# A change to a kernel

A Trainium2 kernel in raw Bass. Each change is traced through the code before it is run; then its result is given, and at the end why.

## The inputs

From the reference program:

~~~python
D_MODEL = 1024
BATCH = 1
SEQ = 256
DEPTH = 1
HEAD_DIM = 64
N_DIFF_HEADS = D_MODEL // 2 // (2 * HEAD_DIM)
DIFF_WIDTH = N_DIFF_HEADS * 2 * HEAD_DIM
N_DIL_HEADS = D_MODEL // 2 // HEAD_DIM
DIL_WIDTH = N_DIL_HEADS * HEAD_DIM
MIX_WIDTH = DIFF_WIDTH + DIL_WIDTH
DIL_PATTERNS = ((128, 1), (512, 4), (2048, 16))
N_BUCKETS = 32
REL_MAX_DIST = 1024
Q_BLOCK = 128
N_EXPERTS = 16
EC_K = 2
D_FF = 256 * ((8 * D_MODEL // 3 + 255) // 256)
NORM_EPS = 1e-6
SUBLN_EPS = 1e-5
NEG = -1e30
DEPTH_2 = 2
GRID_W = 64
CTX_LEN = 256
N_MIXERS = 3
ROPE_THETA = 10000.0
LN_EPS = 1e-5
RMS_EPS = 1e-6
D_FF_2 = 4 * D_MODEL
MLA_HEADS = 8
MLA_Q_RANK = 512
MLA_KV_RANK = 256
MLA_NOPE = 128
MLA_ROPE = 64
MLA_V = 128
NA_HEADS = 16
NA_HEAD_DIM = D_MODEL // NA_HEADS
NA_WIN_ROWS = 8
NA_WIN_COLS = 16
GQA_HEAD_DIM = 128
GQA_Q_HEADS = D_MODEL // GQA_HEAD_DIM
GQA_KV_HEADS = GQA_Q_HEADS // 4
GQA_GROUP = GQA_Q_HEADS // GQA_KV_HEADS
_drawn_inputs = setup_inputs
def setup_inputs(seed=0):
    out = dict(first_inputs(seed))
    for name, value in second_inputs(seed + 1).items():
        if name != "x":
            out[name + "_2"] = value
    return out
def setup_inputs(seed=0):
    import zlib
    import numpy as np
    out = dict(_drawn_inputs(seed))
    spreads = {}
    factors = {'lam_q1': 3.134,
     'lam_q2': 8.0,
     'subln_g': 4.225,
     'norm2_g': 3.586,
     'norm_f_g': 2.85,
     'mla_q_norm_2': 8.0,
     'mla_kv_norm_2': 8.0,
     'na_b_qkv_2': 8.0,
     'na_rpb_2': 8.0}
    for name, (base, spread) in spreads.items():
        noise = np.random.default_rng([zlib.crc32(name.encode()), seed]).standard_normal(out[name].shape)
        drawn = base * np.exp(spread * noise) if base else spread * noise
        out[name] = __import__('jax').numpy.asarray(drawn.astype(out[name].dtype))
    for name, factor in factors.items():
        out[name] = (out[name] * factor).astype(out[name].dtype)
    return out
~~~

## The kernel

This version passes the check below. Parts that the changes do not touch are left out, as marked.

~~~python
from contextlib import ExitStack
import numpy as np
import concourse.bass as bass
from concourse import mybir
F32 = mybir.dt.float32
ALU = mybir.AluOpType
ACT = mybir.ActivationFunctionType
AX = mybir.AxisListType
P = 128
D = 1024
KC = D // P
S = 256
NT = S // P
# ... lines 14 to 18 left out
CAP = 2 * S // N_EXPERTS
# ... lines 20 to 27 left out
ALPHA = 4.0 ** 0.25
NEG = -1e30
SLOTS, SLOT = 8, 3072
# ... lines 31 to 64 left out
        self.sem, self.names, self.done = sem, list(names), 0
# ... lines 66 to 71 left out
class Count:
    def __init__(self, sem):
        self.sem, self.n = sem, 0
    def take(self, k):
        self.n += k
        return self.n - k
# ... lines 78 to 80 left out
def build(nc, A):
    ctx = ExitStack()
    with nc.Block(no_gpsimd_drain=True) as block, ctx:
        def sem(name):
            return ctx.enter_context(nc.semaphore(name))
        def sb(name, shape, on=None):
            return (on or ctx).enter_context(nc.sbuf_tensor(name, [P] + list(shape), F32))
        ps = ctx.enter_context(nc.psum_tensor("ps", [P, 8, 512], F32))
        ring = sb("ring", [SLOTS, SLOT])
# ... lines 90 to 96 left out
        kTc = sb("kTc", [KC, S])
        kpeTc = sb("kpeTc", [S])
        vac = sb("vac", [NT, D])
# ... lines 100 to 103 left out
        slot_loaded = [sem(f"slot{i}_loaded") for i in range(SLOTS)]
        job_done = Count(sem("job_done"))
        job_act = Count(sem("job_act_evac"))
        job_dve = Count(sem("job_dve_evac"))
        score_done = Count(sem("score_done"))
        max_done = Count(sem("max_done"))
        exp_done = Count(sem("exp_done"))
        probT_done = Count(sem("probT_done"))
        probT_sb = Count(sem("probT_sb"))
        pv_done = Count(sem("pv_done"))
        out_done = Count(sem("out_done"))
        ada_done = Count(sem("ada_done"))
        mlp_used = Count(sem("mlp_piece_used"))
        turned_sums = Count(sem("mlp_turned_sums"))
        weight_sums = Count(sem("mlp_weight_sums"))
# ... lines 119 to 124 stand in the diff
        arrival = {}
        fed = [0]
        def plan(src, cols):
            n = len(pieces)
            pieces.append((src, cols))
            loads[n % SLOTS] += 1
            arrival[n] = 16 * loads[n % SLOTS]
            return n
        class Loop:
            def __init__(self, srcs, turns):
                assert len(srcs) % SLOTS == 0
                self.srcs, self.turns, self.n0, self.used = srcs, turns, len(pieces), {}
                for i in range(len(srcs) * turns):
                    if i < SLOTS:
                        plan(*srcs[i](0))
                    else:
                        loads[len(pieces) % SLOTS] += 1
                        arrival[len(pieces)] = 16 * loads[len(pieces) % SLOTS]
                        pieces.append(None)
            def arrived(self, pe, m, i):
                pe.wait_ge(slot_loaded[(self.n0 + i) % SLOTS], m * (16 * len(self.srcs) // SLOTS) + arrival[self.n0 + i])
                return self.n0 + i
            def uses(self, i, s, value, per_turn):
                self.used[i] = (s, value, per_turn)
            def end(self):
                n = len(self.srcs)
                for i in range(n - SLOTS, n):
                    s, value, per = self.used[i]
                    released[self.n0 + n * (self.turns - 1) + i] = (s, value + (self.turns - 1) * per)
            def feed(self, sp):
                assert fed[0] == self.n0 + SLOTS, (fed[0], self.n0)
                n = len(self.srcs)
                def load(m, i, after, turn):
                    s, value, per = self.used[after]
                    src, cols = self.srcs[i](m)
                    dst = slot(self.n0 + i, cols)
# ... lines 161 to 163 left out
                    sp.dma_start(dst, src).then_inc(slot_loaded[(self.n0 + i) % SLOTS], 16)
# ... lines 165 to 172 left out
        def slot(n, cols):
            return ring[:, n % SLOTS, 0:cols]
        def feed(sp, limit=None):
            while fed[0] < len(pieces) and (limit is None or fed[0] < limit):
# ... lines 177 to 179 left out
                if n >= SLOTS:
                    sp.wait_ge(*released[n - SLOTS])
# ... lines 182 to 185 left out
                sp.dma_start(dst, src).then_inc(slot_loaded[n % SLOTS], 16)
                fed[0] += 1
        def arrived(pe, n):
            pe.wait_ge(slot_loaded[n % SLOTS], arrival[n])
        class Run:
# ... lines 191 to 199 left out
            def out_of(self, eng, i):
                j = self.jobs[i]
                s = job_act if j.on == "act" else job_dve
                eng.wait_ge(s.sem, self.first[j.on] + self.pos[i])
            def finished(self, eng):
                for on, s in (("act", job_act), ("dve", job_dve)):
                    if self.count[on]:
                        eng.wait_ge(s.sem, self.first[on] + self.count[on])
            def pe(self, pe, lo=0, hi=None):
                seen = set()
                for i, j in list(enumerate(self.jobs))[lo:hi]:
# ... lines 211 to 222 left out
                    for piece in j.last_of:
                        released[piece] = (job_done.sem, self.base + i + 1)
# ... lines 225 to 230 left out
        class Pass(Run):
# ... lines 232 to 234 left out
            def part(self, i):
                w = 512 // self.per
                return ps[:, self.banks[i // self.per], w * (i % self.per):w * (i % self.per) + w]
            def pe(self, pe, free=None, beside=None, lo=0, hi=None):
                depth = len(self.jobs[0].mms)
                for k in range(depth)[lo:hi]:
# ... lines 241 to 252 left out
                    if self.used is not None:
                        if k < depth - 1:
                            last.then_inc(self.used, 1)
                            released[piece] = (self.used, k + 1)
                        else:
                            released[piece] = (job_done.sem, self.base + len(self.jobs))
            def ev(self, eng, on):
                for i, j in enumerate(self.jobs):
                    if j.on == on:
                        eng.wait_ge(job_done.sem, self.base + (i // self.per + 1) * self.per)
                        j.evac(self.part(i)).then_inc((job_act if on == "act" else job_dve).sem, 1)
# ... lines 264 to 305 left out
        class Attention:
# ... lines 307 to 319 left out
            def pe_units(self, pe):
                def scores(u):
                    if u >= 2:
                        pe.wait_ge(exp_done.sem, self.b["e"] + u - 1)
                    for lo, hi, lhsT, rhs, start, stop in self.units[u]["scores"]:
                        last = nc.tensor.matmul(ps[:, self.bank + u % 2, lo:hi], lhsT, rhs, start=start, stop=stop,
                                                skip_group_check=True)
# ... lines 327 to 382 left out
            def dve_units(self, dve, own, tally):
# ... lines 384 to 391 left out
                def results(u):
# ... lines 393 to 395 left out
                    for t in range(unit["nt"]):
                        out = unit["out"](t)
                        o = 256 * (u % 2) + t * P
                        part = ps[:, self.bank + 3, o:o + out.shape[1]]
# ... lines 400 to 406 left out
                for u, unit in enumerate(self.units):
# ... lines 408 to 415 left out
                    sums = small[:, 8 + 2 * (u % 4):8 + 2 * (u % 4) + nt]
# ... lines 417 to 419 left out
                    nc.vector.reciprocal(inv, sums).then_inc(own, 1)
# ... lines 421 to 430 left out
        class PairAttention:
# ... lines 432 to 443 left out
            def pe(self, pe):
                last_u = len(self.units) - 1
                def scores(u):
                    if u >= 2:
                        pe.wait_ge(self.top, 2 * (u - 1))
                    for b, lo, hi, lhsT, rhs, start, stop in self.units[u]["scores"]:
                        last = nc.tensor.matmul(ps[:, 2 * (u % 2) + b, lo:hi], lhsT, rhs, start=start, stop=stop,
                                                skip_group_check=True)
# ... lines 452 to 523 left out
        class HeadPairs:
# ... lines 525 to 536 left out
            def pe(self, pe):
                n = len(self.units)
                def scores(u):
                    if u >= 2:
                        pe.wait_ge(self.exped, 2 * (u - 1))
                    for b, lo, hi, lhsT, rhs, start, stop in self.units[u]:
                        last = nc.tensor.matmul(ps[:, 2 * (u % 2) + b, lo:hi], lhsT, rhs, start=start, stop=stop,
                                                skip_group_check=True)
# ... lines 545 to 555 left out
                def times_values(j):
# ... lines 557 to 559 left out
                    for b in range(2):
                        for c in range(4):
                            last = nc.tensor.matmul(ps[:, 6 + j % 2, S * b:S * b + S], self.values(2 * j + b, c),
                                                    self.probsT[j % 2][:, b, c, :], start=(c == 0), stop=(c == 3),
                                                    skip_group_check=True)
# ... lines 565 to 574 left out
            def act(self, act):
                for u in range(len(self.units) + 1):
# ... lines 577 to 586 left out
                    if u >= 1:
                        j, t = divmod(u - 1, NT)
                        for b in range(2):
# ... lines 590 to 593 left out
                            nc.scalar.activation(self.probsT[j % 2][:, b, :, t * P:t * P + P],
                                                 ps[:, 4 + i % self.TURNS, :].rearrange("p (c q) -> p c q", c=4),
                                                 ACT.Identity).then_inc(self.copied, 1)
# ... lines 597 to 618 left out
        class FirstAttention:
# ... lines 620 to 673 left out
            def act(self, act, between):
                n = len(self.units)
                for u in range(n + 1):
# ... lines 677 to 685 left out
                    if u >= 1:
                        for b, i in enumerate(self.turns[u - 1]):
# ... lines 688 to 690 left out
                            nc.scalar.activation(self.probsT[(u - 1) % 2][:, b, :, :].rearrange("p c q -> p (c q)"),
                                                 ps[:, 2 + i % 2, :], ACT.Identity).then_inc(self.copied, 1)
                    between(act, u)
            def dve(self, dve):
                n = len(self.units)
                for u in range(n + 1):
# ... lines 697 to 712 left out
                    if unit["lam"] is not None:
                        second = self.columns(2, u, 2, 2)
                        link(dve, nc.vector.tensor_scalar(second, second, unit["lam"], None, ALU.mult))
                    for b in range(2):
                        for t in range(NT):
                            part = self.probs[u % 3][:, b, t * S:t * S + S]
# ... lines 719 to 732 left out
        def link(dve, ins):
            dve_count[0] += 1
            ins.then_inc(dve_own, 1)
            dve.wait_ge(dve_own, dve_count[0])
        def view(tile, a, b):
            return tile[:, :, :].rearrange("p k s -> p (k s)")[:, 0:a * b].rearrange("p (a b) -> p a b", a=a)
# ... lines 739 to 759 left out
        def ln_dve(dve, acts, dves, y, gain, shift, stats, which=""):
# ... lines 761 to 781 left out
        def ln_norm(dve, acts, dves, y, stats, t):
# ... lines 783 to 787 left out
            nc.vector.tensor_scalar(y[:, t, :], y[:, t, :], stats[:, t, 12:13], small[:, 42 + t:43 + t],
                                    ALU.subtract, ALU.mult).then_inc(dves.sem, dves(f"ln_done{t}"))
# ... lines 790 to 793 left out
        def ln_gain(dve, y, t):
            link(dve, nc.vector.tensor_tensor(y[:, t, :], y[:, t, :], lnb[:, 0, :], ALU.mult))
            return nc.vector.tensor_tensor(y[:, t, :], y[:, t, :], lnb[:, 1, :], ALU.add)
# ... lines 797 to 804 left out
        def ln_act(act, acts, dves, which=""):
# ... lines 806 to 814 left out
        def ada_piece(pe, layer, i, base, bank0, first=0, last_k=KC - 1):
# ... lines 816 to 823 left out
            released[n] = (ada_done.sem, base + i + 1)
# ... lines 825 to 869 left out
        first = ExitStack()
        h = sb("h", [NT, D], first)
        hT = sb("hT", [KC, S], first)
        early = ExitStack()
# ... lines 874 to 878 left out
        parts = sb("table_parts", [2, 512], early)
# ... lines 880 to 885 left out
        a1 = Steps(sem("p1_act"), ["sq0", "sd", "h1", "silu", "lam"])
# ... lines 887 to 923 left out
        def _(pe):
# ... lines 925 to 928 left out
            pe.wait_ge(a1.sem, a1.at("h1"))
# ... lines 930 to 962 left out
        def _(act):
# ... lines 964 to 986 left out
            nc.scalar.activation(h[:, 1, :], x[:, 1, :], ACT.Identity, scale=small[:, 1:2]).then_inc(a1.sem, a1("h1"))
# ... lines 988 to 1119 left out
        GROUPS = D_FF2 // (2 * P)
        def mlp_piece(layer, w, g):
            if w == 1:
                return A["mlp_w1_2"][layer].rearrange("(k p) f -> p k f", p=P)[:, :, bass.ds(g * (2 * P), 2 * P)], KC * 2 * P
            return A["mlp_w2_2"][layer, bass.ds(g * (2 * P), 2 * P), :].rearrange("(k p) f -> p k f", p=P), 2 * D
        LEAD, PAIRS = 6, GROUPS // 4
# ... lines 1126 to 1132 left out
        def plan_expert(e):
            for i in range(PIECES):
                if e == 0 and i < EARLY:
                    continue
                moe_ids[e, i] = plan(*moe_piece(e, i))
                plan_mla(ids_c, *CTX_AFTER.get((e, i), ()))
                for after, which in ((KEYS_AFTER, 1), (VALUES_AFTER, 2)):
                    if (e, i) in after:
                        name = after[e, i]
                        r = int(name[2])
                        ids_c[name] = plan(A["na_w_qkv_2"][0, 2 * r * P:2 * (r + 1) * P, D * which:D * (which + 1)]
# ... lines 1144 to 1147 left out
        for d in range(2):
            for i in range(PIECES):
                pair_at[d, i] = len(pair_srcs)
                pair_srcs.append(lambda m, d=d, i=i: moe_piece(m * 2 + (LEAD + d), i))
                if i in MLP_AFTER:
                    w, g = MLP_AFTER[i]
                    pair_at[d, "mlp", i] = len(pair_srcs)
                    pair_srcs.append(lambda m, w=w, g=2 * d + g: mlp_piece(0, w, m * 4 + g))
        pairs = Loop(pair_srcs, PAIRS)
        AFTER_PAIRS = LEAD + 2 * PAIRS
        plan_expert(AFTER_PAIRS)
        FINAL = AFTER_PAIRS + 1
        plan_expert(FINAL)
        ids_x = {}
        plan_mla(ids_x, "dq", "dkv", "uq", "ukv", "o")
# ... lines 1163 to 1174 stand in the diff
        id_na = [[plan(w_qkv[0, 2 * i * P:2 * (i + 1) * P, D * which:D * (which + 1)].rearrange("(k p) f -> p k f", p=P), 2 * D)
                  for i in range(KC // 2)] for which in range(3)]
        id_nao = plan_square(A["na_w_o_2"].rearrange("l (k p) f -> p (l k) f", p=P), 2)
        mlp_n = plan_mlp(1)
        gate_rows = nc.dram_tensor("gate_rows", [4, D], F32).ap()
        gate_stored = sem("gate_rows_stored")
        gate_loaded = Count(sem("gates_loaded"))
        GATES = ((0, 2), (0, 5), (1, 2), (1, 5))
        def store_gate(eng, n):
            layer, which = GATES[n]
            dst = gate_rows[n:n + 1, :].rearrange("o (c p) -> p (o c)", p=P)
            src = modc[:, layer, which * KC:which * KC + KC, 0:1].rearrange("p c o -> p (c o)")
            eng.dma_start(dst, src, allow_slow_non_contiguous=True).then_inc(gate_stored, 16)
        def load_gate(eng, n, gate):
            eng.wait_ge(gate_stored, 32 if n < 2 else 64)
            eng.dma_start(gate[:, :], gate_rows[n:n + 1, :].partition_broadcast(P).rearrange("q o d -> q (o d)"))\
               .then_inc(gate_loaded.sem, 16)
            gate_loaded.take(16)
# ... lines 1193 to 1197 left out
        sq = view(kTc, 4, 512)[:, 0:2, :]
# ... lines 1199 to 1204 left out
        junk = view(kTc, 2, D)[:, 1, :]
# ... lines 1206 to 1209 left out
        v2 = Steps(sem("p2_dve"), ["row3", "subvar", "sub", "mod", "var", "h", "lmax", "aff", "slot", "sel"])
        run_ada = Run(ada_jobs(0, 0, rows0[:, 0:2, :]) + ada_jobs(0, 1, rows0[:, 2:4, :]))
        run_m = Run(transposes(DIFF_HEADS, lambda t, c: mix[:, t, c * P:(c + 1) * P], lambda c: hT[:, c, :],
                               scale=lambda c: scol[:, c:c + 1]))
        def out_jobs():
            jobs = []
            for t in range(NT):
                for half in range(2):
                    mms = [((P, 0, 512), hT[:, k, t * P:(t + 1) * P], sq_at(id_out, k, 512 * half, 512 * half + 512),
                            k == 0, k == KC - 1, False, id_out[k][0]) for k in range(KC)]
                    part = x[:, t, 512 * half:512 * half + 512]
# ... lines 1221 to 1243 left out
        def _(pe):
# ... lines 1245 to 1267 left out
            pe.wait_ge(v2.sem, v2.at("slot"))
# ... lines 1269 to 1300 left out
        def _(dve):
# ... lines 1302 to 1319 left out
            for i in (1, 4):
                part = modc[:, 0, 8 * i:8 * i + 8, :]
# ... lines 1322 to 1351 left out
            nc.vector.tensor_scalar(work[0:16, :], affT[0:16, :], -1.0, None, ALU.add).then_inc(v2.sem, v2("slot"))
# ... lines 1353 to 1361 left out
        def one_plus(dve, i):
            part = modc[:, 1, 8 * i:8 * i + 8, :]
            link(dve, nc.vector.tensor_scalar(part, part, 1.0, None, ALU.add))
        ln_loaded = Count(sem("ln_loaded"))
        streams = (x, cx)
        def modulated(layer, which, s, dst, off=0):
# ... lines 1368 to 1370 left out
        def gate_jobs(layer, which, s, gB, on=None):
# ... lines 1372 to 1378 left out
        def load_ln(act, which, layer, lnb):
            for i, g in enumerate("gb"):
                act.dma_start(lnb[:, i, :], A[f"ln{which}_{g}_2"][layer:layer + 1, :].partition_broadcast(P)
                              .rearrange("q o d -> q (o d)")).then_inc(ln_loaded.sem, 16)
            ln_loaded.take(32)
        def gated(bank, part, gate):
            link(nc.vector, nc.vector.tensor_tensor(bank, bank, gate, ALU.mult))
            return nc.vector.scalar_tensor_tensor(part, part, ALPHA, bank, ALU.mult, ALU.add)
        def square_jobs(oT, where, s, gB):
            jobs = []
            for t in range(NT):
                for half in range(2):
                    mms = [((P, 0, 512), oT[:, k, t * P:(t + 1) * P], sq_at(where, k, 512 * half, 512 * half + 512),
                            k == 0, k == KC - 1, False, where[k][0]) for k in range(KC)]
                    part = streams[s][:, t, 512 * half:512 * half + 512]
                    gate = gB[:, 512 * half:512 * half + 512]
# ... lines 1395 to 1397 left out
        class LatentAttention:
            def __init__(self, s, ids, buf, banks):
                self.s, self.buf = s, buf
                name = f"mla{s}"
                hT, qT, cq, ckv, kpe, cqT, ckvT, qpe, qpeT = (buf[k] for k in
# ... lines 1403 to 1590 left out
            def tokens_dve(self, dve):
                cq, ckv, kpe, a, v = self.buf["cq"], self.buf["ckv"], self.buf["kpe"], self.a, self.v
                def invert(i, width, squares, var, root):
                    dve.wait_ge(a.sem, a.at(squares))
                    part = small[:, i:i + 2]
                    nc.vector.tensor_scalar(part, part, 1.0 / width, 1e-6, ALU.mult, ALU.add).then_inc(v.sem, v(var))
# ... lines 1597 to 1614 left out
                dve.wait_ge(ln_loaded.sem, ln_loaded.n)
# ... lines 1616 to 1649 left out
        buf = {"hT": hT, "qT": sb("c_qT", [KC, S], ex), "qpe": sb("c_qpe", [NT, 512], ex), "qpeT": sb("c_qpeT", [4, S], ex)}
# ... lines 1651 to 1660 left out
        gB = view(buf["qpe"], 1, D)[:, 0, :]
# ... lines 1662 to 1687 left out
        for t in range(NT):
            for half in range(2):
                mms = [((P, 0, 512), buf["hT"][:, k, t * P:(t + 1) * P], ctx_w("nv", k, 512 * half, 512), k == 0, k == KC - 1,
                        False, ids_c[f"nv{k // 2}"]) for k in range(KC)]
                def ev(bank, t=t, half=half):
                    part = slice(512 * half, 512 * half + 512)
# ... lines 1694 to 1768 left out
        def expert_act(act, e, beside=None):
# ... lines 1770 to 1773 left out
            nc.scalar.activation(hgT[:, 0:512], ps[:, 3, :], ACT.Identity).then_inc(e_trA, 1)
# ... lines 1775 to 1777 left out
            nc.scalar.activation(ye[:, 0:512], ps[:, 1, :], ACT.Identity).then_inc(e_yA, 1)
        def expert_dve(dve, e, beside=None):
            for n, (lo, hi, gate, up) in enumerate(((0, 512, ps[:, 0, :], ps[:, 1, :]),
                                                    (512, 768, ps[:, 2, 0:256], ps[:, 2, 256:512]))):
                part = eg[:, lo:hi]
                dve.wait_ge(e_exp, e * 2 + (n + 1))
                nc.vector.tensor_scalar(part, part, 1.0, None, ALU.add).then_inc(e_own, 1)
                dve.wait_ge(e_own, e * 6 + (3 * n + 1))
                nc.vector.reciprocal(part, part).then_inc(e_own, 1)
                dve.wait_ge(e_own, e * 6 + (3 * n + 2))
                nc.vector.tensor_tensor(part, gate, part, ALU.mult).then_inc(e_own, 1)
                dve.wait_ge(e_own, e * 6 + (3 * n + 3))
                nc.vector.tensor_tensor(part, up, part, ALU.mult).then_inc(e_h, 1)
# ... lines 1791 to 1805 left out
        def _(pe):
# ... lines 1807 to 1869 left out
            def straight(e):
# ... lines 1871 to 1876 left out
                def used(i):
# ... lines 1878 to 1882 left out
            with pe.Fori(0, PAIRS) as m:
                for d in range(2):
                    def piece(i):
                        return slot(pairs.arrived(pe, m, pair_at[d, i]), SLOT)
                    def used(i):
                        pairs.uses(pair_at[d, i], moe_used, (LEAD + d) * PIECES + i + 1, 2 * PIECES)
                    def mlp_part(i):
# ... lines 1890 to 1901 left out
                        else:
                            pe.wait_ge(c_square, m * 4 + (2 * d + g + 1))
                            w2 = slot(n, 2 * D).rearrange("p (k f) -> p k f", k=2)
# ... lines 1905 to 1923 left out
        def _(pool):
            run_g.finished(pool)
            nc.gpsimd.memset(own[:, :, :], 0.0).then_inc(gathered_out, 1)
            with pool.Fori(0, N_EXPERTS) as e:
# ... lines 1928 to 1932 left out
                for t in range(NT):
                    mine = own[:, t, 0:CAP].rearrange("p (o s) -> p o s", o=1).to_broadcast([P, 4, CAP])
                    gate = own[:, t, CAP:CAP + 1].rearrange("p (o s) -> p o s", o=1).to_broadcast([P, 4, CAP])
# ... lines 1936 to 1938 left out
        def _(act):
            nc.scalar.activation(small[:, 63:64], zeros[:, 0:1], ACT.Identity).then_inc(e_sc, 1)
# ... lines 1941 to 1980 left out
        def _(dve):
# ... lines 1982 to 2005 left out
            def ctx_norm(dve):
                dve.wait_ge(ln_loaded.sem, 32)
# ... lines 2008 to 2026 left out
            dve.wait_ge(ln_loaded.sem, 64)
# ... lines 2028 to 2036 left out
        second = ExitStack()
        gB = sb("gB", [D], second)
# ... lines 2039 to 2044 left out
        def _(act):
            act.wait_ge(e_add, N_EXPERTS + 1)
            act.dma_start(lnb[:, 0, :], A["norm_f_g"].partition_broadcast(P)).then_inc(ln_loaded.sem, 16)
# ... lines 2048 to 2060 left out
        def mixer_end(name, layer, s, att, o, oT, where, before=None, beside=None, lnb_free=None):
# ... lines 2062 to 2082 left out
            def _(act):
# ... lines 2084 to 2086 left out
                load_ln(act, 1, layer, lnb)
                last = act_pre(act) if act_pre else nc.scalar.activation(small[:, 60:61], zeros[:, 0:1], ACT.Identity)
# ... lines 2089 to 2095 left out
            def _(dve):
# ... lines 2097 to 2101 left out
                run_t.ev(dve, "dve")
                fold_ln(dve, fold, 0, layer, layer, 3)
                dve.wait_ge(gate_loaded.sem, gate_at)
                for t in range(NT):
                    for half in range(2):
                        i = 2 * t + half
                        run_w.ev(dve, "dve", i, i + 1)
                        run_w.out_of(dve, i)
                        last = ln_stats(dve, x, stats, t, half)
                    link(dve, last)
                    ln_norm(dve, a, v, x, stats, t)
            def banks_free(eng):
                run_w.finished(eng)
            def normed(eng, t):
# ... lines 2116 to 2144 stand in the diff
                    pe.wait_ge(beside.rows_out, 1)
                run_t.pe(pe, input_normed)
# ... lines 2147 to 2156 stand in the diff
                                                           (1, 1, sums[4], H["22"]))):
                        if n == 2 and g == 0:
                            pe.wait_ge(turned_sums.sem, tsb + 1)
                        if n == 3:
                            pe.wait_ge(weight_sums.sem, wsb + 2 * g + 1)
                        if n == 6:
                            pe.wait_ge(weight_sums.sem, wsb + 2 * g + 2)
                        for k in range(4):
                            last = nc.tensor.matmul(ps[:, bank + b, at * P:at * P + P], lhs[:, k, :], rhs[:, k, :],
# ... lines 2166 to 2213 stand in the diff
            def _(dve):
                run_t.ev(dve, "dve")
                run_t.finished(dve)
                nc.vector.tensor_tensor(T[1], H["12"], H["11"], ALU.subtract)
                link(dve, nc.vector.tensor_tensor(T[3], H["22"], H["12"], ALU.subtract))
                link(dve, nc.vector.tensor_tensor(T[2], H["22"], T[1], ALU.subtract))
                nc.vector.tensor_tensor(T[4], H["21"], T[2], ALU.subtract).then_inc(turned_sums.sem, 1)
                def add_weights(g):
                    arrived(dve, ids[1, g])
                    if g >= 2:
                        dve.wait_ge(first_done.sem, fb + g - 1)
                    W, sums = weights(g)
                    nc.vector.tensor_tensor(sums[1], W["21"], W["22"], ALU.add)
                    link(dve, nc.vector.tensor_tensor(sums[3], W["11"], W["21"], ALU.subtract))
# ... lines 2228 to 2235 stand in the diff
                        return y.rearrange("p (i s) -> p i s", i=1).to_broadcast([P, 2, P])
                    dve.wait_ge(first_done.sem, fb + g + 1)
                    link(dve, nc.vector.tensor_copy(parts[:, 7, :], b0[:, 0:P]))
                    link(dve, nc.vector.tensor_tensor(parts[:, 0:7:6, :], two(b0[:, P:3 * P]), both(parts[:, 7, :]), ALU.add))
                    link(dve, nc.vector.tensor_tensor(parts[:, 5, :], parts[:, 6, :], b0[:, 3 * P:4 * P], ALU.add))
                    link(dve, nc.vector.tensor_tensor(parts[:, 3:5, :], parts[:, 5:7, :], both(b1[:, 0:P]), ALU.add))
# ... lines 2242 to 2272 stand in the diff
                    if beside and t == NT - 1:
                        beside.dve_rest(dve)
                    if finish:
                        dve.wait_ge(ln_loaded.sem, ln_loaded.n)
                        dve.wait_ge(v.sem, v.at(f"ln_done{t}"))
                        finish(dve, t)
            st.close()
            def normed(eng, t):
                eng.wait_ge(v.sem, v.at(f"ln_done{t}"))
            return normed
        st = ExitStack()
        buf = {k: sb(f"x_{k}", shape, st) for k, shape in
               {"hT": [KC, S], "qT": [MLA_HEADS, S], "work": [3 * D], "ckv": [NT, KV_RANK + ROPE], "kpe": [NT, 2 * ROPE],
                "ckvT": [2, S], "qpeT": [4, S], "kT": [KC, S], "kpeT": [S], "va": [NT, D]}.items()}
        for i, (k, n) in enumerate((("cq", NT), ("cqT", 4), ("qpe", NT))):
# ... lines 2288 to 2303 left out
        def _(act):
            lat.tokens_act(act)
            load_gate(act, 0, gB)
# ... lines 2307 to 2333 left out
        banks_free, normed = mixer_end("mla0_end", 0, 0, lat.att, None, buf["qT"], ids_x["o"],
# ... lines 2335 to 2370 left out
        st = ExitStack()
# ... lines 2372 to 2423 left out
        def _(dve):
            run_tx.ev(dve, "dve")
            run_tx.finished(dve)
            dve.wait_ge(ln_loaded.sem, na_lnb)
# ... lines 2428 to 2434 left out
        flat = hT2[:, :, :].rearrange("p k s -> p (k s)")
# ... lines 2436 to 2472 left out
        banks_free, normed = mixer_end("na_end", 1, 0, att, None, oT, id_nao, lnb_free=lambda act: act.wait_ge(na_gain, 1))
# ... lines 2474 to 2509 left out
~~~

## The check

Each version is built for the chip and then run in the instruction-level simulator with its race detector on. The run must end, and the outputs must be finite and agree with the reference within bounds. A version can fail by a data race, a semaphore race, a deadlock, NaN or inf, wrong values, a read of memory that it has not written, or a refusal by the build. The simulator fills memory that was never written with NaN and refuses most reads of bytes that still belong to an earlier tile.

## Change 1, to the kernel above

~~~diff
--- before.py
+++ after.py
@@ -119,6 +119,9 @@
         first_done = Count(sem("mlp_first_done"))
         combined = Count(sem("mlp_combined"))
         square_done = Count(sem("square_done"))
+        products_done = Count(sem("mlp_products_done"))
+        joined = Count(sem("mlp_products_joined"))
+        first_product_out = Count(sem("mlp_first_product_out"))
         pieces = []
         released = {}
         loads = [0] * SLOTS
@@ -1163,12 +1166,7 @@
         plan_ada(1, 8, SPLIT)
         LATE = 3
         def plan_mlp(layer):
-            ids = {(1, 0): plan(*mlp_piece(layer, 1, 0))}
-            for g in range(GROUPS):
-                if g + 1 < GROUPS:
-                    ids[1, g + 1] = plan(*mlp_piece(layer, 1, g + 1))
-                ids[2, g] = plan(*mlp_piece(layer, 2, g))
-            return ids
+            return {(w, g): plan(*mlp_piece(layer, w, g)) for w in (1, 2) for g in range(GROUPS)}
         mlp_x = plan_mlp(0)
         plan_ada(1, SPLIT, 16)
         w_qkv = A["na_w_qkv_2"]
@@ -2116,29 +2114,48 @@
                 eng.wait_ge(v.sem, v.at(f"ln_done{t}"))
             return banks_free, normed
         def mlp(name, layer, s, ids, banks_free, input_normed, prefetch=None, beside=None, tail=None, finish=None):
+            FAST = GROUPS - LATE
             st = ExitStack()
             hT = sb(f"{name}_hT", [KC, S], st)
             tokens = sb(f"{name}_tokens", [4, 4, P], st)
             fourth = sb(f"{name}_fourth", [2, 4, P], st)
             parts = sb(f"{name}_parts", [8, P], st)
-            h1 = sb(f"{name}_h1", [4, 2, S], st)
-            gB = sb(f"{name}_gate", [D], st)
+            even_sums = sb(f"{name}_even_sums", [4, P], st)
+            h1_own = sb(f"{name}_h1", [8, 2, S], st)
             run_t = Turned(x, lambda c: hT[:, c, :], lambda c: fold[:, 0, c:c + 1], lambda c: fold[:, 1, c:c + 1])
             a, v = Steps(sem(f"{name}_act"), ["ln_sd0", "ln_sd1"]), Steps(sem(f"{name}_dve"), ["gain"] + ln_names())
-            used = mlp_used.take(GROUPS - LATE + 3)
+            used = mlp_used.take(FAST - 1 + 3)
             ln1_loaded = ln_loaded.n
-            tsb, wsb, fb, cb, qb = (turned_sums.take(1), weight_sums.take(2 * GROUPS), first_done.take(GROUPS),
+            tsb, wsb, fb, cb, qb = (turned_sums.take(1), weight_sums.take(2 * GROUPS + 2 * FAST), first_done.take(GROUPS),
                                     combined.take(GROUPS), square_done.take(GROUPS))
+            pb, jb, yb = products_done.take(7), joined.take(7), first_product_out.take(1)
             upper, lower = slice(0, 4), slice(4, 8)
             here, there = slice(0, P), slice(P, 2 * P)
             H = {"11": hT[:, upper, here], "12": hT[:, upper, there], "21": hT[:, lower, here], "22": hT[:, lower, there]}
             T = {i + 1: tokens[:, i, :, :] for i in range(4)}
+            def h1(g):
+                if g < 8:
+                    return h1_own[:, g, :, :]
+                tile = kTc if g < 12 else vac
+                return view(tile, 4, 512)[:, g % 4, :].rearrange("p (f s) -> p f s", f=2)
             def weights(g):
                 w = slot(ids[1, g], KC * 2 * P).rearrange("p (k f) -> p k f", k=KC)
                 rest = ring[:, ids[1, g] % SLOTS, KC * 2 * P:SLOT].rearrange("p (i k f) -> p i k f", i=2, k=4)
                 W = {"11": w[:, upper, here], "12": w[:, lower, here], "21": w[:, upper, there], "22": w[:, lower, there]}
                 sums = {1: rest[:, 0, :, :], 2: rest[:, 1, :, :], 3: W["21"], 4: fourth[:, g % 2, :, :]}
                 return W, sums
+            def second_weights(g):
+                w = slot(ids[2, g], 2 * D).rearrange("p (k f) -> p k f", k=2)
+                rest = ring[:, ids[2, g] % SLOTS, 2 * D:SLOT].rearrange("p (i f) -> p i f", i=2)
+                W = {"11": w[:, 0, 0:512], "12": w[:, 0, 512:1024], "21": w[:, 1, 0:512], "22": w[:, 1, 512:1024]}
+                sums = {1: rest[:, 0, :], 2: rest[:, 1, :], 3: W["12"],
+                        4: fourth[:, g % 2, :, :].rearrange("p k f -> p (k f)")}
+                y = h1(g)
+                Y = {"11": y[:, 0, here], "12": y[:, 1, here], "21": y[:, 0, there], "22": y[:, 1, there]}
+                side = (even_sums if g % 2 == 0 else parts)[:, 0:4, :]
+                return W, sums, Y, {i + 1: side[:, i, :] for i in range(4)}
+            BANK = {1: 6, 2: 5, 6: 4, 7: 3, 5: 2, 3: 1, 4: 0}
+            LATE_BANK = {(0, 0): 7, (0, 1): BANK[1], (1, 0): BANK[2], (1, 1): BANK[6]}
             @block.tensor
             def _(pe):
                 if beside:
@@ -2147,10 +2164,12 @@
                 run_t.finished(pe)
                 def first(g):
                     arrived(pe, ids[1, g])
-                    if g >= 2:
-                        pe.wait_ge(combined.sem, cb + g - 1)
+                    if g == 2:
+                        banks_free(pe)
+                    if g >= 4:
+                        pe.wait_ge(combined.sem, cb + g - 3)
                     W, sums = weights(g)
-                    bank = 2 * (g % 2)
+                    bank = 2 * (g % 4)
                     for n, (b, at, lhs, rhs) in enumerate(((0, 0, W["11"], H["11"]), (0, 1, W["12"], H["21"]),
                                                            (1, 2, W["22"], T[4]), (0, 3, sums[3], T[3]),
                                                            (1, 0, sums[1], T[1]), (0, 2, sums[2], T[2]),
@@ -2166,48 +2185,74 @@
                                                     start=(k == 0), stop=(k == 3), skip_group_check=True)
                     last.then_inc(first_done.sem, 1)
                     released[ids[1, g]] = (first_done.sem, fb + g + 1)
-                def second(g, t, half):
+                def product(n, g):
+                    W, sums, Y, side = second_weights(g)
+                    lhs, rhs = {1: (Y["11"], W["11"]), 2: (Y["12"], W["21"]), 3: (side[4], W["22"]), 4: (Y["22"], sums[4]),
+                                5: (side[1], sums[1]), 6: (side[2], sums[2]), 7: (side[3], sums[3])}[n]
+                    if g == 0:
+                        pe.wait_ge(combined.sem, cb + GROUPS - 3 + BANK[n] // 2)
+                    return nc.tensor.matmul(ps[:, BANK[n], :], lhs, rhs, start=(g == 0), stop=(g == FAST - 1),
+                                            skip_group_check=True)
+                def plain(g, t, half):
                     w2 = slot(ids[2, g], 2 * D).rearrange("p (k f) -> p k f", k=2)
                     for fc in range(2):
-                        last = nc.tensor.matmul(ps[:, 4 + 2 * t + half, :], h1[:, g % 4, fc, t * P:(t + 1) * P],
-                                                w2[:, fc, 512 * half:512 * half + 512], start=(g == 0 and fc == 0),
+                        last = nc.tensor.matmul(ps[:, LATE_BANK[t, half], :], h1(g)[:, fc, t * P:(t + 1) * P],
+                                                w2[:, fc, 512 * half:512 * half + 512], start=(g == FAST and fc == 0),
                                                 stop=(g == GROUPS - 1 and fc == 1), skip_group_check=True)
                     return last
-                early = GROUPS - LATE
-                first(0)
                 for g in range(GROUPS):
-                    if g + 1 < GROUPS:
-                        first(g + 1)
+                    first(g)
+                for g in range(FAST):
                     arrived(pe, ids[2, g])
                     pe.wait_ge(square_done.sem, qb + g + 1)
-                    if g == 0:
-                        banks_free(pe)
-                    for t in range(NT if g < early else 1):
-                        for half in range(2):
-                            last = second(g, t, half)
-                    if g < early:
+                    sums_at = wsb + 2 * GROUPS + 2 * g
+                    if g < FAST - 1:
+                        for n in (2, 3, 7, 5, 6, 4, 1):
+                            if n == 3:
+                                pe.wait_ge(weight_sums.sem, sums_at + 1)
+                            if n == 4:
+                                pe.wait_ge(weight_sums.sem, sums_at + 2)
+                            last = product(n, g)
                         last.then_inc(mlp_used.sem, 1)
                         released[ids[2, g]] = (mlp_used.sem, used + g + 1)
+                    else:
+                        pe.wait_ge(weight_sums.sem, sums_at + 2)
+                        for n in (1, 2, 6, 7, 5, 3, 4):
+                            product(n, g).then_inc(products_done.sem, 1)
+                        released[ids[2, g]] = (products_done.sem, pb + 7)
+                for g in range(FAST, GROUPS):
+                    arrived(pe, ids[2, g])
+                    pe.wait_ge(square_done.sem, qb + g + 1)
+                    plain(g, 0, 0)
+                    if g == FAST:
+                        pe.wait_ge(first_product_out.sem, yb + 1)
+                    last = plain(g, 0, 1)
                 last.then_inc(mlp_used.sem, 1)
                 for half in range(2):
-                    for g in range(early, GROUPS):
-                        last = second(g, 1, half)
+                    pe.wait_ge(joined.sem, jb + 1 + half)
+                    for g in range(FAST, GROUPS):
+                        last = plain(g, 1, half)
                     last.then_inc(mlp_used.sem, 1)
-                for g in range(early, GROUPS):
-                    released[ids[2, g]] = (mlp_used.sem, used + early + 3)
+                for g in range(FAST, GROUPS):
+                    released[ids[2, g]] = (mlp_used.sem, used + FAST - 1 + 3)
                 if beside:
+                    pe.wait_ge(joined.sem, jb + 7)
                     beside.pe_rest(pe)
             @block.sync
             def _(sp):
                 feed(sp)
             @block.scalar
             def _(act):
+                banks_free(act)
                 load_gate(act, 2 * layer + 1, gB)
                 if prefetch:
                     prefetch(act)
                 run_t.ev(act, "act")
                 act.wait_ge(v.sem, v.at("gain"))
                 load_ln(act, 2, layer, lnb)
+                act.wait_ge(products_done.sem, pb + 1)
+                nc.scalar.activation(tokens[:, 0, :, :].rearrange("p k f -> p (k f)"), ps[:, BANK[1], :], ACT.Identity)\
+                  .then_inc(first_product_out.sem, 1)
                 ln_root(act, a, v, 0)
                 ln_root(act, a, v, 1)
             @block.vector
@@ -2228,8 +2273,28 @@
                     nc.vector.tensor_tensor(sums[2], sums[1], W["11"], ALU.subtract).then_inc(weight_sums.sem, 1)
                     dve.wait_ge(weight_sums.sem, wsb + 2 * g + 1)
                     nc.vector.tensor_tensor(sums[4], W["12"], sums[2], ALU.subtract).then_inc(weight_sums.sem, 1)
+                def add_second(g):
+                    arrived(dve, ids[2, g])
+                    dve.wait_ge(square_done.sem, qb + g + 1)
+                    if g >= 2:
+                        dve.wait_ge(mlp_used.sem, used + g - 1)
+                    elif g == 0:
+                        dve.wait_ge(first_done.sem, fb + GROUPS - 1)
+                    else:
+                        dve.wait_ge(square_done.sem, qb + GROUPS)
+                        dve.wait_ge(first_done.sem, fb + GROUPS)
+                    W, sums, Y, side = second_weights(g)
+                    nc.vector.tensor_tensor(side[1], Y["21"], Y["22"], ALU.add)
+                    nc.vector.tensor_tensor(side[3], Y["11"], Y["21"], ALU.subtract)
+                    nc.vector.tensor_tensor(sums[1], W["12"], W["11"], ALU.subtract)
+                    link(dve, nc.vector.tensor_tensor(sums[3], W["22"], W["12"], ALU.subtract))
+                    nc.vector.tensor_tensor(side[2], side[1], Y["11"], ALU.subtract)
+                    link(dve, nc.vector.tensor_tensor(sums[2], W["22"], sums[1], ALU.subtract))
+                    nc.vector.tensor_tensor(side[4], Y["12"], side[2], ALU.subtract).then_inc(weight_sums.sem, 1)
+                    nc.vector.tensor_tensor(sums[4], sums[2], W["21"], ALU.subtract).then_inc(weight_sums.sem, 1)
                 def combine(g):
-                    b0, b1 = ps[:, 2 * (g % 2), :], ps[:, 2 * (g % 2) + 1, :]
+                    bank = 2 * (g % 4)
+                    b0, b1 = ps[:, bank, :], ps[:, bank + 1, :]
                     def two(y):
                         return y.rearrange("p (i s) -> p i s", i=2)
                     def both(y):
@@ -2242,31 +2307,55 @@
                     nc.vector.tensor_tensor(parts[:, 1:3, :], parts[:, 4:6, :], two(b1[:, P:3 * P]), ALU.add)\
                       .then_inc(combined.sem, 1)
                     dve.wait_ge(combined.sem, cb + g + 1)
-                    if g >= 4:
-                        dve.wait_ge(mlp_used.sem, used + g - 3)
                     c = parts[:, 0:4, :].rearrange("p i s -> p (i s)")
-                    nc.vector.scalar_tensor_tensor(h1[:, g % 4, :, :].rearrange("p a b -> p (a b)"), c, 0.0, c, ALU.max, ALU.mult)\
+                    nc.vector.scalar_tensor_tensor(h1(g).rearrange("p f s -> p (f s)"), c, 0.0, c, ALU.max, ALU.mult)\
                       .then_inc(square_done.sem, 1)
+                def join():
+                    def flat(i):
+                        return tokens[:, i, :, :].rearrange("p k f -> p (k f)")
+                    C = view(hT, 4, 512)
+                    one, u2, u3 = flat(0), flat(1), flat(2)
+                    dve.wait_ge(first_product_out.sem, yb + 1)
+                    for i, (out, left, n, op) in enumerate(((C[:, 0, :], one, 2, ALU.add), (u2, one, 6, ALU.add),
+                                                            (u3, u2, 7, ALU.add), (C[:, 1, :], u2, 5, ALU.add),
+                                                            (C[:, 3, :], u3, 5, ALU.add), (C[:, 1, :], C[:, 1, :], 3, ALU.add),
+                                                            (C[:, 2, :], u3, 4, ALU.subtract))):
+                        dve.wait_ge(products_done.sem, pb + (1, 2, 6, 7, 5, 3, 4).index(n) + 1)
+                        nc.vector.tensor_tensor(out, left, ps[:, BANK[n], :], op).then_inc(joined.sem, 1)
+                        dve.wait_ge(joined.sem, jb + i + 1)
+                    for t in range(NT):
+                        for half in range(2):
+                            part, gate = C[:, 2 * t + half, :], gB[:, 512 * half:512 * half + 512]
+                            y = x[:, t, 512 * half:512 * half + 512]
+                            link(dve, nc.vector.tensor_tensor(part, part, gate, ALU.mult))
+                            last = nc.vector.scalar_tensor_tensor(y, y, ALPHA, part, ALU.mult, ALU.add)
+                    link(dve, last)
                 add_weights(0)
                 if tail:
                     fold_ln(dve, fold, 1, layer, layer + 1, 0)
                 for g in range(GROUPS):
                     if g + 1 < GROUPS:
                         add_weights(g + 1)
+                    else:
+                        add_second(0)
                     combine(g)
-                    if g == GROUPS // 2:
-                        dve.wait_ge(ln_loaded.sem, ln1_loaded)
-                        for t in range(NT):
-                            last = ln_gain(dve, x, t)
+                dve.wait_ge(ln_loaded.sem, ln1_loaded)
+                for g in range(FAST - 1):
+                    add_second(g + 1)
+                    if g in (2, 4):
+                        last = ln_gain(dve, x, g // 2 - 1)
+                    if g == 4:
                         last.then_inc(v.sem, v("gain"))
                 dve.wait_ge(v.sem, v.at("gain"))
+                dve.wait_ge(gate_loaded.sem, gate_loaded.n)
+                join()
                 for t in range(NT):
-                    if t == 0:
-                        dve.wait_ge(gate_loaded.sem, gate_loaded.n)
                     for half in range(2):
-                        dve.wait_ge(mlp_used.sem, used + GROUPS - LATE + 1 + (1 + half) * t)
-                        link(dve, gated(ps[:, 4 + 2 * t + half, :], x[:, t, 512 * half:512 * half + 512],
-                                        gB[:, 512 * half:512 * half + 512]))
+                        dve.wait_ge(mlp_used.sem, used + FAST + (1 + half) * t)
+                        bank = ps[:, LATE_BANK[t, half], :]
+                        y = x[:, t, 512 * half:512 * half + 512]
+                        link(dve, nc.vector.tensor_tensor(bank, bank, gB[:, 512 * half:512 * half + 512], ALU.mult))
+                        link(dve, nc.vector.tensor_tensor(y, y, bank, ALU.add))
                         last = ln_stats(dve, x, stats, t, half)
                     link(dve, last)
                     ln_norm(dve, a, v, x, stats, t)
~~~

### Trace

**1. The diff, hunk by hunk.**
- Hunk 1: three new semaphores, `products_done`, `joined`, `first_product_out`.
- Hunk 2: `plan_mlp` plans all w1 pieces, then all w2 pieces.
- Hunk 3: `h1` becomes one region per group (`h1_own` for g<8, `kTc` for 8–11, `vac` for 12–15); new `even_sums`; the local `gB` tile is removed, so the outer `gB` is used; new counts; `second_weights`, `BANK`, `LATE_BANK`.
- Hunk 4: `first(g)` uses banks `2*(g%4)` and +1; `banks_free(pe)` moves to g==2; the wait becomes `cb + g - 3`.
- Hunk 5: `product` (seven products in banks 0–6, g<FAST); `plain` (banks 7, 6, 5, 4); ScalarE gains `banks_free(act)` and a copy of bank 6 into `tokens[:, 0]`.
- Hunk 6: `add_second` on VectorE; `combine` uses the new banks.
- Hunk 7: `join`, a moved `ln_gain`, a new final accumulation.

**2. Numbers.** D_FF_2 = 4096, so GROUPS = 16 and FAST = 13. `mlp_used` takes 15: 12 increments for g=0..11, plus 1, plus 2. `weight_sums` takes 32+26 = 58, and `add_weights` gives 32, `add_second` 13×2 = 26. `products_done` 7, `joined` 7 and `first_product_out` 1 equal their increments.

**3. Ring.** w1 pieces g take ids n..n+15, w2 pieces n+16..n+31. Piece (2,0) needs `released` of (1,8), which is `first_done` fb+9. VectorE waits for (2,0) in `add_second(0)` after `combine(14)`, so no cycle forms. The last three w2 pieces are held together, 3 of 8 slots. `rest` spans 2048:3072, two parts of 512, inside SLOT.

**4. Banks in `first`.** g=0: banks 0,1; g=2: 4,5 after `banks_free(pe)`; g=3: 6,7; g=4: banks 0,1 after cb+1 (`combine(0)`); g=15: banks 6,7 after cb+12 (`combine(11)`). The mixer's bank numbers are left out.

`product` at g=0 waits `cb + 13 + BANK[n]//2`: bank 0/1 → cb+13 (group 12), 2/3 → cb+14, 4/5 → cb+15, 6 → cb+16 (group 15). Each equals the last user of that bank. After the last `first`, bank 7 is first written by `plain(13,0,0)`, behind the cb+16 wait of `product(1, 0)`.

**5. Late banks.** Bank 6 is rewritten after `first_product_out` yb+1. Bank 5 (n=2) is rewritten after `joined` jb+1, the join step i=0 that reads n=2. Bank 4 (n=6) follows jb+2, step i=1. `join` reads bank 2 twice, from one engine. VectorE reads banks 3,2,1,0 only after their `products_done` value, and PE writes none of them until `joined` jb+7.

**6. Algebra.** side1 = Y21+Y22, side2 = side1−Y11, side3 = Y11−Y21, side4 = Y12−side2. sums1 = W12−W11, sums2 = W22−sums1, sums3 = W22−W12, sums4 = sums2−W21. C11 = P1+P2, U2 = P1+P6, U3 = U2+P7, C12 = U2+P5+P3, C22 = U3+P5, C21 = U3−P4: the Winograd form. Y's lhsT slices are [f-chunk, token tile], so Y12 = `y[:, 1, here]` pairs with W21 = `w[:, 1, 0:512]`. x becomes ALPHA·x + gate·C, then + gate·late.

**7. The in-place write of `sums[3]`.** `sums[3]` is `W["12"]`. The line before it reads that region: `tensor_tensor(sums[1], W["12"], W["11"])`, unlinked. This is a write after a read on one engine with a FIFO queue. The printed passing `add_weights` has the same pair (`sums[1]` reads `W["21"]`, then `sums[3]` overwrites it). The Trainium skill, PSUM page, calls the VectorE queue strict FIFO, and the earlier op consumes its input as it streams; this pair stays as a small risk.

**8. Read-after-write inside `add_second`.** `side[2]` reads `side[1]`, written before the first `link`, whose increment sits on a later instruction of the same queue. `sums[2]` reads `sums[1]`, same link. `side[4]` reads `side[2]`, and `sums[4]` reads `sums[2]`; both follow the second link. `W["22"]`, `W["21"]` are DMA-written and covered by `arrived`.

PE reads: n=7,5,6,3 after `sums_at + 1`, which is on `side[4]`, last in queue of their writers; n=4 after +2. g=12 waits +2.

**9. Reuse of `fourth`, `parts`, `even_sums`.** `add_second(0)` writes `fourth[0]`, last read by `first(14)`: waits fb+15. It writes `even_sums`, not `parts`, which `combine(15)` still uses. `add_second(1)` writes `parts[0:4]` and `fourth[1]`: waits qb+16 and fb+16. For g≥2, `used + g - 1` is the increment of group g−2; g=12 waits used+11, group 10.

**10. Can `weight_sums` be met by another increment?** All increments come from VectorE in queue order. `add_weights(15)` gives +31, +32, then `add_second(0)` +33, +34, equal to `sums_at`+1, +2 at g=0. `mlp_used` and `products_done` are raised by matmuls only, which complete in program order according to the Trainium skill's TensorE page.

**11. `tokens` and `hT` overwritten.** ScalarE writes `tokens[:, 0]` after pb+1, a matmul later than every `first` read of T[1]. VectorE reads of T[1] precede `turned_sums`, which PE awaited. `join` writes `tokens[1:3]` and `hT` after yb+1, which chains to the same point. ScalarE's evacuations into `hT` are covered by `run_t.finished(dve)`. In the gating loop each `part` is linked before use, and `link(dve, last)` precedes the final adds to x.

**12. Does `kTc`/`vac` still have a reader?** `combine(8)` writes `kTc`, `combine(12)` writes `vac`, in both layers. Their names and their place beside `kpeTc` suggest context keys and values; the jobs with `ctx_w("nv", …)` read `na_w_qkv_2`, which the neighbourhood layer uses after mlp 0. The printed lines build `ids_c[name]` from `na_w_qkv_2` columns `which` 1 and 2 (`KEYS_AFTER`, `VALUES_AFTER`) during the expert phase, so context keys and values for layer 1 exist before mlp 0 runs and must be held somewhere until `na_end`. The destination in `ev(bank, …)` is left out. The MLA context keys and values also need a home until layer 0's attention, which ends before mlp 0; `kTc`, `kpeTc`, `vac` form exactly an MLA set (kT, kpeT, va, as in `x_` buffers). Both sets coexist, so the layer-1 set needs other tiles; lines 100–103 after `vac` are left out. The printed lines show no reader after mlp 0 begins. Ordering: `combine(8)` follows `banks_free(pe)`, the end of the mixer's output jobs.

**13. The shared `gB`.** The mixer's VectorE evacuations read `gB`; the reload follows `banks_free(act)` = `run_w.finished`. `join` waits `gate_loaded.n`. The final reads precede the next mixer's load by lines left out. `banks_free(act)` depends only on mixer work; no cycle.

**14. Gain and deadlock.** `ln_gain` runs at g=2 (t=0) and g=4 (t=1), after `ln1_loaded`. ScalarE waits "gain", loads ln2, waits pb+1. PE's g=12 needs `add_second(12)`, issued before `join`. Final waits are used+13, +13, +14, +15, equal to the three late increments.

**15. Space and legality.** Growth per partition: `h1` +8 KiB, `even_sums` +2 KiB, `gB` −4 KiB, net 6 KiB; the total cannot be formed from printed lines. Each VectorE op has at most one PSUM input; matmul outputs are at most 512 fp32. Three semaphores are added to an unprinted total.

**16. Weighing.** No printed line gives a certain fault. Possible ones, by order met: SBUF overflow at build, an unlinked VectorE pair in `add_second`, a later reader of `kTc`/`vac`. The riskiest new access is `plain` rewriting bank 6 while ScalarE copies it, closed by `pe.wait_ge(first_product_out.sem, yb + 1)`. The version is expected to pass.

Verdict before the run: it passes the check (chance of passing: 66 in 100).

### Result

The version passed the check. It also gave the right result on a Trainium2 chip.

## Why change 1 passed

A near version failed with a data race:

~~~text
RaceCondition: Single-core race (core 0)
WRITE(mlp_x_parts) without proper synchronization with prior op READ(mlp_x_parts) which is DVE instruction #889, but this WRITE is only synchronized with DVE instructions through #888.
Prior Instruction I-8569 : DVE TensorScalarPtr wait:S[mlp_combined]>=16 out=[dt.float32@vac_set+1536:[[2048, 128], [1, 512]]] in=[dt.float32@mlp_x_parts_set:[[1024, 128], [1, 512]], 0, dt.float32@mlp_x_parts_set:[[1024, 128], [1, 512]]] op0=AluOpType.max reverse0=False op1=AluOpType.mult reverse1=False apply_transpose=False is_tensor_scalar_addr=False is_scalar_tensor_tensor=True is_tensor_tensor_scan=False negate_second_output=False  update:S[square_done]++1
[cut]
~~~

From that version to this one:

~~~diff
--- before.py
+++ after.py
@@ -2282,4 +2282,5 @@
                         dve.wait_ge(first_done.sem, fb + GROUPS - 1)
                     else:
+                        dve.wait_ge(square_done.sem, qb + GROUPS)
                         dve.wait_ge(first_done.sem, fb + GROUPS)
                     W, sums, Y, side = second_weights(g)
~~~

The tightest spot is the reuse of `parts` as the odd groups' side buffer: `side = (even_sums if g % 2 == 0 else parts)[:, 0:4, :]`. `combine(15)` ends with the `scalar_tensor_tensor` that reads `parts[:, 0:4, :]`, writes `h1(15)` and increments `square_done`. Only waits separate it from `add_second(1)`, whose first instruction writes `side[1]` = `parts[:, 0, :]`.

The message names this reader: I-8569 waits `mlp_combined>=16`, so g = 15, and writes `vac_set+1536`, which is `g % 4` = 3 times 512. The write was synchronized only through DVE #888; the read is #889. The writer is cut from the message; in the printed code the first write to `parts` after that read is `side[1]` in `add_second(1)`. In the near version the waits of `add_second(1)` were `qb + 2`, met by `combine(1)`, plus DMA and TensorE counts. None follows the completion of #889. The added `dve.wait_ge(square_done.sem, qb + GROUPS)` waits for qb+16, the increment on that instruction.

The rule comes from the message: queue order on VectorE did not order this write after the read. For the chip, the Trainium skill's "VectorE: DVE Perf Modes" measures only same-engine read-after-write as unsafe and does not cover write-after-read. Whether the near version would harm a chip is not run.

The trace in hindsight. Step 9 decided it: it names `parts[0:4]` and the qb+16 wait in `add_second(1)`, the line the near version lacked.

Step 16 ranks `plain` rewriting bank 6 as the riskiest access; the near version broke at `parts` instead. Step 7 leaned on FIFO order, which the message did not accept for `parts`. The pass shows only that the unlinked `W["12"]` pair was not reported, and the reason is not printed.

Steps 4, 12, 13 and 15 rested on left-out lines, and step 12 also on a guess from names. The pass settles SBUF space, the semaphore total, and that no later reader of `kTc` or `vac` is harmed.

To carry over. When a change reuses a VectorE scratch tile for a new purpose, find the tile's last reader and check that the first new write follows, directly or through a chain of waits by other engines, a wait on a semaphore value raised by that reader or by a later compute instruction or drain of its engine, or, where both are on VectorE, follows an explicit drain between them. An earlier value of the same semaphore, or a count from another engine, did not order them here.
